# A change to a kernel

A Trainium2 kernel in Tile. Each change is traced through the code before it is run; then its result is given, and at the end why.

## The inputs

From the reference program:

~~~python
D_MODEL = 1024
BATCH = 1
SEQ = 1024
DEPTH = 2
GRID_W = 64
CTX_LEN = 256
HEAD_DIM = 64
A_HEADS = 8
A_KV_HEADS = 2
A_GROUP = A_HEADS // A_KV_HEADS
B_HEADS = 8
NA_ROWS = 8
NA_COLS = 16
Q_BLOCK = 128
ROPE_THETA = 10000.0
MLA_HEADS = 16
MLA_Q_LORA = 768
MLA_KV_LORA = 256
MLA_NOPE_DIM = 64
MLA_ROPE_DIM = 32
MLA_V_DIM = 64
D_FF = 2816
CONV_WIDTH = 3
N_MOD = 6
EPS = 1e-6
DEEPNORM_ALPHA = (2 * DEPTH) ** 0.25
DEEPNORM_BETA = (8 * DEPTH) ** -0.25
HEAD_SCALE = HEAD_DIM ** -0.5
MLA_SCALE = (MLA_NOPE_DIM + MLA_ROPE_DIM) ** -0.5
_A_Q = A_HEADS * HEAD_DIM
_A_KV = A_KV_HEADS * HEAD_DIM
_B_W = B_HEADS * HEAD_DIM
EVEN_IN_DIM = _A_Q + 2 * _A_KV + 3 * _B_W
EVEN_SPLITS = (_A_Q, _A_Q + _A_KV, _A_Q + 2 * _A_KV, _A_Q + 2 * _A_KV + _B_W, _A_Q + 2 * _A_KV + 2 * _B_W)
EVEN_OUT_DIM = (A_HEADS + B_HEADS) * HEAD_DIM
ODD_IN_DIM = MLA_Q_LORA + MLA_KV_LORA + MLA_ROPE_DIM
ODD_OUT_DIM = MLA_HEADS * MLA_V_DIM
kernel_name = 'hybrid_gqa_natten_mla_convglu_dit'
~~~

The reference program's inputs, by name, type and shape:

~~~text
x: float32 [1, 1024, 1024]
c: float32 [1, 1024]
ctx: float32 [1, 256, 1024]
c_ctx: float32 [1024]
l0_w_ada: float32 [1024, 6144]
l0_b_ada: float32 [6144]
l0_w_in: float32 [1024, 2304]
l0_q_gain: float32 [64]
l0_k_gain: float32 [64]
l0_rpb: float32 [8, 15, 31]
l0_w_out: float32 [1024, 1024]
l0_ln1_g: float32 [1024]
l0_ln1_b: float32 [1024]
l0_w_up: float32 [1024, 5632]
l0_conv_w: float32 [3, 2816]
l0_conv_b: float32 [2816]
l0_w_down: float32 [2816, 1024]
l0_ln2_g: float32 [1024]
l0_ln2_b: float32 [1024]
l1_w_ada: float32 [1024, 6144]
l1_b_ada: float32 [6144]
l1_w_in: float32 [1024, 1056]
l1_cq_gain: float32 [768]
l1_ckv_gain: float32 [256]
l1_w_uq: float32 [768, 1536]
l1_w_ukv: float32 [256, 2048]
l1_w_out: float32 [1024, 1024]
l1_ln1_g: float32 [1024]
l1_ln1_b: float32 [1024]
l1_w_up: float32 [1024, 5632]
l1_conv_w: float32 [3, 2816]
l1_conv_b: float32 [2816]
l1_w_down: float32 [2816, 1024]
l1_ln2_g: float32 [1024]
l1_ln2_b: float32 [1024]
~~~

## The kernel

This version passes the check below. Parts that the changes do not touch are left out, as marked.

~~~python
import heapq
import itertools
from contextlib import ExitStack
import concourse.bass as bass
import concourse.tile as tile
from concourse import mybir
from concourse.masks import make_identity
from concourse._compat import with_exitstack
F32 = mybir.dt.float32
F32R = mybir.dt.float32r
AF = mybir.ActivationFunctionType
ALU = mybir.AluOpType
AX = mybir.AxisListType
PSUM = bass.MemoryType.PSUM
DRAM = bass.MemoryType.DRAM
P = 128
D = 1024
KB = D // P
NX = 1024
NCTX = 256
NT = NX + NCTX
NTT = NT // P
# ... lines 23 to 26 left out
HEAD_SCALE = 0.125
# ... lines 28 to 30 left out
WINDOWS = (0, 8, 24, 32)
GQA_SCHED = {
    "period": 6.9, "sb": (-2.298, -2.26), "sa": (-1.989, -1.955), "m0": -1.631, "mx": -2.127, "mc": -1.747,
# ... lines 34 to 37 left out
NAT_SCHED = {
    "period": 4.1, "sb": (-2.129, -2.002), "sa": (-1.77, -1.658), "m0": -1.478, "mx": -1.975, "mc": -1.644,
# ... lines 40 to 43 left out
MLA_SCHED = {
    "period": 7.6, "sb": (-2.003, -1.947), "sa": (-1.783, -1.62), "m0": -1.211, "mx": -1.85, "mc": -1.583,
# ... lines 46 to 48 left out
def attention(tc, pa, pp, ident, mone, units, engines=("tensor", "scalar", "vector")):
# ... lines 50 to 54 left out
    def region(tag, sched):
# ... lines 56 to 62 left out
        return psum[:, 0 : sched["wide"]] if tag == "sa" else psum[:, 1536:2560]
    def plan_context(i, u, sched):
# ... lines 65 to 67 left out
        st = pa.tile([P, 3, 4], F32, name=f"st_{name}", tag="stc", bufs=2)
        scores, probs, tps, parts, avs = {}, {}, {}, {}, {}
        def score(h):
            ps = scores[h] = region("t", sched)
            passes = u["context"][h]["passes"]
            for j in range(2):
                for pi, (q, k) in enumerate(passes):
                    nc.tensor.matmul(
                        ps[:, j * 256 : j * 256 + 256], q[:, NX + j * P : NX + j * P + P], k[:, NX:NT],
                        start=pi == 0, stop=pi == len(passes) - 1,
                    )
        def maximum(h):
            nc.vector.reduce_max(
                st[:, 0, 2 * h : 2 * h + 2], scores[h].rearrange("p (j k) -> p j k", k=256), axis=AX.X, negate=True
            )
        def exponential(h):
            pt = probs[h] = pa.tile([P, 512], F32, name=f"p_{name}_{h}", tag="pc", bufs=2)
            for j in range(2):
                c = 2 * h + j
                nc.scalar.activation(
                    pt[:, j * 256 : j * 256 + 256], scores[h][:, j * 256 : j * 256 + 256], AF.Exp,
                    bias=st[:, 0, c : c + 1], scale=1.0, accum_out=st[:, 1, c : c + 1],
                )
            nc.gpsimd.tensor_tensor(
                st[:, 2, 2 * h : 2 * h + 2], st[:, 1, 2 * h : 2 * h + 2], mone[:, 0:2], ALU.pow
            )
            for j in range(2):
                x = pt[:, j * 256 : j * 256 + 256]
                nc.gpsimd.tensor_scalar(x, x, st[:, 2, 2 * h + j : 2 * h + j + 1], 0.0, op0=ALU.mult, op1=ALU.add)
        def transpose(h):
            tp = tps[h] = region("t", sched)
            for kt in range(2):
                for j in range(2):
                    o, c = (2 * kt + j) * P, j * 256 + kt * P
                    nc.tensor.transpose(tp[:, o : o + P], probs[h][:, c : c + P], ident)
            ph = pa.tile([P, 512], F32R, name=f"ph_{name}_{h}", tag="ph", bufs=5)
            pl = pa.tile([P, 512], F32R, name=f"pl_{name}_{h}", tag="pl", bufs=5)
            parts[h] = (ph, pl)
            nc.scalar.copy(ph, tp)
        def low(h):
            nc.vector.tensor_tensor(parts[h][1], tps[h], parts[h][0].bitcast(F32), ALU.subtract)
        def weighted(h):
            avs[h] = region("av", sched)
            for kt in range(2):
                for part, m in enumerate(parts[h]):
                    nc.tensor.matmul(
                        avs[h], u["context"][h]["v"][:, u["context"][h]["vc"] + kt, :],
                        m[:, kt * 256 : kt * 256 + 256], start=kt == 0 and part == 0, stop=kt == 1 and part == 1,
                    )
        def finish(h):
            tmp = pa.tile([64, 256], F32, name=f"avt_{name}_{h}", tag="avt", bufs=3)
            nc.scalar.copy(tmp, avs[h][64:128, :])
            nc.vector.tensor_add(u["y"][64 * h : 64 * h + 64, NX:NT], avs[h][0:64, :], tmp)
        for key, f in (("s", score), ("m", maximum), ("e", exponential), ("t", transpose), ("l", low)):
            for h in range(2):
                at(sc[key] + h * sc["d"], lambda f=f, h=h: f(h))
        gap = sched["av"] + 1 - sched["fin"]
        for n, f in enumerate((weighted, finish)):
            for h in range(2):
                at(sched["fin"] - 1 + (n + h + 1) * gap / 4, lambda f=f, h=h: f(h))
    def plan(i, u, sc):
        def at(t, f):
            heapq.heappush(ops, (i + sc["period"] * t, next(serial), f))
        name = u["name"]
        nq = 2
        win, bias = u.get("window", (None, None))
        nown = NTT - 2 if win is None else 16
# ... lines 135 to 174 stand in the diff
            for n, f in enumerate(lst):
                at(t0 + (t1 - t0) * n / len(lst), f)
        def probs(j):
            if pts[j] is None:
                pts[j] = pa.tile([P, NT], F32, name=f"p_{name}_{j}", tag="p", bufs=6)
            return pts[j]
        def source(j, n):
            bank, c0, w = segs[j][n]
            return u["s"][bank][:, c0 : c0 + w], sum(x[2] for x in segs[j][:n]), w
        def maximum(j, n):
            src, _, w = source(j, n)
            if bias is not None:
                nc.vector.tensor_tensor_reduce(
                    probs(j)[:, :w], src, bias[:, 384 * j : 384 * j + 640], -1.0, 3e38, ALU.add, ALU.min,
                    accum_out=st[:, j, 2:3],
                )
            elif len(segs[j]) == 1:
                nc.vector.reduce_max(st[:, j, 2:3], src, axis=AX.X, negate=True)
            else:
                nc.vector.reduce_max(st[:, j, n : n + 1], src, axis=AX.X)
        def both(j):
            nc.vector.tensor_scalar(
                st[:, j, 2:3], st[:, j, 0:1], st[:, j, 1:2], -1.0, op0=ALU.max, op1=ALU.mult
            )
        def exponential(j, n):
            src, o, w = source(j, n)
            pt = probs(j)[:, o : o + w]
            nc.scalar.activation(
                pt, src if bias is None else pt, AF.Exp, bias=st[:, j, 2:3], scale=1.0 if bias is None else -1.0,
                accum_out=st[:, j, 4 + n : 5 + n],
            )
        def normal(j):
            tot = st[:, j, 4:5]
            if len(segs[j]) == 2:
                tot = st[:, j, 6:7]
                nc.gpsimd.tensor_tensor(tot, st[:, j, 4:5], st[:, j, 5:6], ALU.add)
            nc.gpsimd.tensor_tensor(st[:, j, 7:8], tot, mone[:, 0:1], ALU.pow)
            for c in range(0, sum(x[2] for x in segs[j]), 640):
                pt = probs(j)[:, c : c + 640]
                nc.gpsimd.tensor_scalar(pt, pt, st[:, j, 7:8], 0.0, op0=ALU.mult, op1=ALU.add)
        for j in range(nq):
            for n in range(len(segs[j])):
                at(sc["m0" if j == 0 else "mx" if n == 0 else "mc"], lambda j=j, n=n: maximum(j, n))
                at(sc["e0" if j == 0 else "ex" if n == 0 else "ec"], lambda j=j, n=n: exponential(j, n))
            if len(segs[j]) == 2:
                at(max(sc["mx"], sc["mc"]) + 0.001, lambda j=j: both(j))
            at((max(sc["ex"], sc["ec"]) if j else sc["e0"]) + 0.001, lambda j=j: normal(j))
        blocks = {}
        for j in range(nq):
            if win is None:
                own, ctx0 = [(t, t * P) for t in range(8)], NX
            else:
                own = [(4 * win + j + t, 256 * j + t * P) for t in range(3)]
                ctx0 = 0 if j else 384
            for t, c in own + [(nown + t, ctx0 + t * P) for t in range(2)]:
                blocks.setdefault(t, []).append((j, c))
        groups, cur, w = [], [], 0
        for kt in sorted(blocks, key=lambda kt: (-len(blocks[kt]), kt)):
            bw = len(blocks[kt]) * P
            if w + bw > 512:
                groups.append((cur, w))
                cur, w = [], 0
            cur.append((kt, w, blocks[kt]))
            w += bw
        groups.append((cur, w))
# ... lines 240 to 243 left out
        def transpose(g):
# ... lines 245 to 250 left out
            ph = pa.tile([P, 512], F32R, name=f"ph_{nm}", tag="ph", bufs=5)
            pl = pa.tile([P, 512], F32R, name=f"pl_{nm}", tag="pl", bufs=5)
            parts[g] = (ph, pl)
            if g < ngp:
                raw = pa.tile([P, 512], F32, name=f"pr_{nm}", tag="pr", bufs=2)
# ... lines 256 to 266 left out
        def weighted(g):
# ... lines 268 to 270 left out
            for kt, off, bl in grp:
                bw = len(bl) * P
                q0 = bl[0][0] * P
                first = g == order[0] and kt == grp[0][0]
                last = g == order[-1] and kt == grp[-1][0]
                for part, m in enumerate(parts[g]):
                    nc.tensor.matmul(
                        u["av"][:, q0 : q0 + bw], u["v"][:, kt, :], m[:, off : off + bw],
                        start=first and part == 0, stop=last and part == 1, skip_group_check=True,
# ... lines 280 to 285 left out
        def finish():
            tmp = pa.tile([64, 256], F32, name=f"avt_{name}", tag="avt", bufs=3)
# ... lines 288 to 290 left out
            if "parts" in u:
                y = pa.tile([P, 256], F32, name=f"y_{name}", tag="ys", bufs=2)[r0 : r0 + 64]
# ... lines 293 to 299 left out
            dst = u["y"][r0 : r0 + 64, 0:NX]
            if win is None:
                dst = dst[:, u["qt"][0] * P : u["qt"][0] * P + 256]
            else:
                dst = dst.rearrange("p (r c) -> p r c", c=64)[:, :, 16 * win : 16 * win + 16]
                hi, lo = (a.rearrange("p (r c) -> p r c", c=16) for a in (hi, lo))
            nc.vector.tensor_add(dst, hi, lo)
# ... lines 307 to 309 left out
    with tc.manual_schedule(engines={getattr(nc, e).engine for e in engines}):
        early = pa.tile([P, 2], F32, name="early", tag="early", bufs=1)
        nc.scalar.activation(early, mone, AF.Exp)
        nxt, place = 0, 0
        while nxt < len(units) or ops:
            while nxt < len(units):
                sched, make = units[nxt]
                if ops and ops[0][0] < place + sched["period"] * (min(sched["sa"][0], sched["sb"][0]) - 0.01):
# ... lines 318 to 325 left out
def tile_hybrid_block(ctx: ExitStack, tc: tile.TileContext, *aps):
    nc = tc.nc
    A = dict(zip(_INS + _CONSTS, aps[:-1]))
# ... lines 329 to 332 left out
    def split_hi(dst, src, eng):
        if eng == "act":
            nc.scalar.copy(dst, src)
        elif eng == "dve":
            nc.vector.tensor_copy(dst, src)
        else:
            nc.gpsimd.tensor_scalar(dst, src, 1.0, 0.0, op0=ALU.mult, op1=ALU.add)
    def split_lo(dst, src, hi, eng):
        e = nc.vector if eng == "dve" else nc.gpsimd
        e.tensor_tensor(dst, src, hi.bitcast(F32), ALU.subtract)
# ... lines 343 to 349 left out
    dram = ctx.enter_context(tc.tile_pool(name="dram", bufs=1, space=DRAM))
# ... lines 351 to 373 left out
    def mod(l, c, j, m=None):
        a = mods[l][:, c, 8 * j : 8 * j + 8]
        return a if m is None else a[:, m : m + 1]
    def vec(l, name, m=None):
        o = {"g1": 0, "b1": 8, "g2": 16, "b2": 24, "w0": 32, "w1": 54, "w2": 76, "cb": 98}[name]
        n = 8 if o < 32 else 22
        a = vec_l[l][:, o : o + n]
        return a if m is None else a[:, m : m + 1]
    q_scr = [dram.tile([2, P, NT], F32, name=f"q_scr{i}") for i in range(8)]
    k_scr = [dram.tile([2, P, NT], F32, name=f"k_scr{i}") for i in range(5)]
    v_scr = dram.tile([NT, 10, P], F32, name="v_scr")
    y_scr = dram.tile([D, NT], F32, name="y_scr")
    x2_scr = dram.tile([D, NX], F32, name="x2_scr")
    q1_scr = [dram.tile([2, 256, NX], F32, name=f"q1_scr{i}") for i in range(4)]
    qr_scr = [dram.tile([2, P, NX], F32, name=f"qr_scr{i}") for i in range(4)]
    k1_scr = [dram.tile([2, 256, NT], F32, name=f"k1_scr{i}") for i in range(4)]
    v1_scr = [dram.tile([NT, 4, P], F32, name=f"v1_scr{i}") for i in range(4)]
    kr_scr = dram.tile([2, 32, NT], F32, name="kr_scr")
# ... lines 392 to 406 left out
    def ln_stats(src, pool, name):
        st = pool.tile([P, 2, 6], F32, name=f"st_{name}", tag="st", bufs=3)
        nc.vector.bn_stats(st[:, 0, :], src[:, 0:512])
        nc.vector.bn_stats(st[:, 1, :], src[:, 512:1024])
        mv = pool.tile([P, 2], F32, name=f"mv_{name}", tag="mv", bufs=3)
        nc.vector.bn_aggr(mv, st.rearrange("p a b -> p (a b)"))
# ... lines 413 to 421 left out
    wp = pw.enter_context(wait_pool("w0", "right"))
    def load_unit(w_ap, c0, n, name, pool_only=False):
        raw = wp.tile([P, KB, n], F32, name=f"wr_{name}", tag="wr", bufs=1)
        nc.sync.dma_start(raw, cols(w_ap[:, c0 : c0 + n]))
        def split():
            wh = wp.tile([P, KB, n], F32R, name=f"wh_{name}", tag="wh", bufs=2)
            wl = wp.tile([P, KB, n], F32R, name=f"wl_{name}", tag="wl", bufs=2)
            def steps():
                for i in range(0, KB, 2):
                    ks = slice(i, i + 2)
                    split_hi(wh[:, ks], raw[:, ks], "act")
                    split_lo(wl[:, ks], raw[:, ks], wh[:, ks], "pool" if pool_only or i % 4 == 0 else "dve")
# ... lines 434 to 436 left out
    def ada_piece(l, q, conds, ptile, tl):
# ... lines 438 to 455 left out
        def rows():
# ... lines 457 to 474 left out
        return column_sums(), rows()
# ... lines 476 to 490 left out
    with ExitStack() as es:
# ... lines 492 to 498 left out
        def ada_step(n):
            for rows in list(ada_late):
                if next(rows, 0) == 0:
                    ada_late.remove(rows)
            while n and (ada_state or ada_jobs):
                if not ada_state:
                    ada_state.append(
# ... lines 506 to 509 left out
                if next(ada_state[0][0], 0) == 0:
                    ada_late.append(ada_state.pop()[1])
# ... lines 512 to 561 left out
        def transposed_x(ci):
# ... lines 563 to 565 left out
            for k in range(KB):
# ... lines 567 to 571 left out
                dst = hT[ci][1][k]
                if k % 2:
                    nc.vector.tensor_copy(dst, pt[:, :cn])
                else:
                    nc.scalar.copy(dst, pt[:, :cn])
# ... lines 577 to 597 left out
            row = s0.tile([4, 512], F32, name=f"row_{b}", tag="row", bufs=2)
# ... lines 599 to 634 left out
        sums = [[psm(f"ps_f_{b}_{ci}") for ci in range(2)] for b in range(2)]
        short = pst("ps_f_2")
        for b in range(2):
            sums[b].append(short[:, b * 256 : b * 256 + 256])
        ada_block(1)
        for q in range(4):
            if q in (1, 2):
                ada_block(q + 1)
            for k in (2 * q, 2 * q + 1):
                for ci in range(3):
                    modulate(ci, k)
                for ci in range(3):
                    hh, hl = hT[ci]
                    for b in range(2):
                        f = slice(b * P, (b + 1) * P)
                        mvs = tiled(3, ci, hh[k]), tiled(3, ci, hl[k])
                        for i, (st, mv) in enumerate(three(wh[:, k, f], wl[:, k, f], *mvs)):
                            nc.tensor.matmul(
                                sums[b][ci] if ci == 2 else sums[b][ci].rearrange("p (b r c) -> p b r c", b=4, c=16),
                                st, mv, start=k == 0 and i == 0 and not (ci == 2 and b),
# ... lines 655 to 658 left out
        def load_vectors():
            for l in range(2):
# ... lines 661 to 668 left out
                vectors.append(r)
            perm_f = s1.tile([P, P], F32, name="perm_f", tag="t2", bufs=2)
            nc.sync.dma_start(perm_f, A["rot_perm"])
            vectors.append(perm_f)
# ... lines 673 to 683 left out
        def qk_tokens(ps, H, gi, t, name, done):
# ... lines 685 to 692 left out
            qn = s1.tile([P, 256], F32, name=f"qn_{name}", tag="qn", bufs=6)
            t1 = s1.tile([P, 256], F32, name=f"t1_{name}", tag="t1", bufs=2)
            t2 = s1.tile([P, 256], F32, name=f"t2_{name}", tag="t2", bufs=2)
            def scale():
                for h in range(H):
                    nc.vector.scalar_tensor_tensor(
                        qn[:, h * 64 : h * 64 + 64], ps[:, h * 64 : h * 64 + 64], ss[:, 2, h : h + 1], gbc[:, gi, :],
# ... lines 700 to 703 left out
                q3 = qn[:, :n].rearrange("p (h d) -> p h d", d=64)
                q4 = qn[:, :n].rearrange("p (h d e) -> p h d e", d=32, e=2)
# ... lines 706 to 716 left out
            def rotate():
                if t < 8:
                    nc.vector.tensor_add(qn[:, :n], t1[:, :n], t2[:, :n])
                done(qn)
            waiting.append([scale, rotate])
        waiting = []
        def step():
            ready, waiting[:] = list(waiting), []
            for w in ready:
                w.pop(0)()
                if w:
                    waiting.append(w)
# ... lines 729 to 750 left out
        def value_parts(dst, ps):
            src = ps.rearrange("p (h d) -> p h d", d=64)
            split_hi(dst[:, :, 0:64], src, "act")
            split_lo(dst[:, :, 64:128], src, dst[:, :, 0:64], "dve")
        silu_done = []
        def store_parts(ev, dst, c0, n):
            (nc.scalar if silu_done else nc.sync).dma_start(
                dst[:, :, c0 : c0 + n].rearrange("s c t -> c s t"), ev[:, :, :n].bitcast(F32)
            )
        def kv_handle(t, ps):
            vt = s1.tile([P, 2, P], F32R, name=f"vt_{t}", tag="vt", bufs=2)
            qk_tokens(ps[:, 0:128], 2, 1, t, f"k{t}", lambda qn: flush(t, qn, [k_scr[0]], "k"))
            value_parts(vt, ps[:, 128:256])
            nc.sync.dma_start(v_scr[t * P : (t + 1) * P, 0:2, :], vt.bitcast(F32))
        def flush(t, qn, dsts, name):
            for b, dst in enumerate(dsts):
# ... lines 767 to 770 left out
                nc.tensor.transpose(pt[:, (t % 4) * P : (t % 4 + 1) * P], qn[:, b * P : (b + 1) * P], ident)
                if t % 4 == 3 or t == NTT - 1:
                    n = (t % 4 + 1) * P
                    c0 = (t // 4) * 512
                    def parts(pt=pt, dst=dst, c0=c0, n=n, b=b):
# ... lines 776 to 778 left out
                        store_parts(ev, dst, c0, n)
                    waiting.append([parts])
        def feature_block(u, b, ci, ps):
            c0, cn = CHUNKS[ci]
            dst, sc = (q_scr[2 * u - 2 + b], HEAD_SCALE) if u < 5 else (k_scr[2 * u - 9 + b], 1.0)
# ... lines 784 to 788 left out
            store_parts(ev, dst, c0, cn)
# ... lines 790 to 801 left out
        for ui, u in list(enumerate(units))[1:]:
            wh, wl, split = loaded.pop(ui)
            run(split)
            if ui == 4:
                nc.vector.tensor_copy(silu_late, silu_c)
                silu_done.append(1)
# ... lines 808 to 810 left out
            if ui == 8:
                first = [
                    wp.tile([P, KB * 256], dt, name=f"first_{tag}", tag=tag, bufs=n)[:, :NT].bitcast(F32)
                    for tag, dt, n in (("wr", F32, 1), ("wh", F32R, 2), ("wl", F32R, 2))
                ]
                for s, r in enumerate((0, 64)):
                    nc.sync.dma_start(first[2][r : r + 64], q_scr[0][s, 0:64])
                for s in range(2):
                    for r in (0, 64):
                        nc.sync.dma_start(first[s][r : r + 64], k_scr[0][s, 0:64])
                first = [f.bitcast(F32R) for f in first]
            if u == 2:
                tok_unit(wh, wl, kv_handle, lambda: load_next(ui + 1))
            elif u < 2:
                def q_handle(t, ps, u=u):
                    qk_tokens(
                        ps, 4, 0, t, f"q{u}_{t}", lambda qn: flush(t, qn, [q_scr[2 * u], q_scr[2 * u + 1]], f"q{u}")
                    )
                tok_unit(wh, wl, q_handle, lambda: load_next(ui + 1))
            elif u >= 7:
                def v_handle(t, ps, u=u):
                    vt = s1.tile([P, 4, P], F32R, name=f"vn_{u}_{t}", tag="vn", bufs=2)
                    value_parts(vt, ps)
                    h0 = 2 + (u - 7) * 4
                    nc.scalar.dma_start(v_scr[t * P : (t + 1) * P, h0 : h0 + 4, :], vt.bitcast(F32))
                tok_unit(wh, wl, v_handle, lambda: load_next(ui + 1))
                assert ui < 8 or not (ada_late or ada_state or ada_jobs)
            else:
                for b in range(2):
                    for ci, (c0, cn) in enumerate(CHUNKS):
                        if b == 0 and ci == 1:
                            load_next(ui + 1)
                        split_step()
                        ps = pp.tile([P, 512], F32, name=f"ps_f{u}_{b}_{ci}", tag="mm", bufs=4)
                        hh, hl = hT[ci]
                        dst = ps[:, :cn]
                        if u == 4 and ci < 2:
                            dst = dst.rearrange("p (b r c) -> p b r c", b=4, c=16)
                        mm_acc(
                            dst,
                            [p3 for k in range(KB) for p3 in three(
                                wh[:, k, b * P : (b + 1) * P], wl[:, k, b * P : (b + 1) * P],
                                tiled(u, ci, hh[k]), tiled(u, ci, hl[k]))],
                        )
                        feature_block(u, b, ci, ps[:, :cn])
                        step()
                        ada_step(6 if cn == 512 else 4)
    manual.close()
    psA.close()
    pool_h.close()
    with pw, ExitStack() as es:
        pa = es.enter_context(wait_pool("att0", "left"))
        def load_v(h):
            v = pa.tile([P, 18, P], F32R, name=f"v_{h}", tag="v", bufs=2)
            if h < 2:
                nc.sync.dma_start(v[:, 0:NTT, :].bitcast(F32), v_scr[:, h, :].rearrange("(t p) c -> p t c", p=P))
                return v
            grid = v_scr[0:NX, h, :].rearrange("(g r c) d -> r c g d", r=4, c=64)
            for w, w0 in enumerate(WINDOWS):
                for r in range(4):
                    nc.sync.dma_start(
                        v[32 * r : 32 * r + 32, 4 * w : 4 * w + 4, :].bitcast(F32), grid[r, w0 : w0 + 32]
                    )
            nc.sync.dma_start(v[:, 16:18, :].bitcast(F32), v_scr[NX:NT, h, :].rearrange("(t p) c -> p t c", p=P))
            return v
        def load_k(src, h, name):
            k = pa.tile([P, 2, NT], F32R, name=f"k_{name}", tag="k", bufs=3)
            for r in (0, 64):
                nc.sync.dma_start(
                    k[r : r + 64].bitcast(F32), src[:, 64 * h : 64 * h + 64, :].rearrange("s d t -> d s t")
                )
            return k[:, 0, :], k[:, 1, :]
        def load_q(src, h, name):
# ... lines 884 to 890 stand in the diff
                tb = pa.tile([P, 3, 1024], F32, name=f"bias_{s}")
                nc.gpsimd.memset(tb[:, :, 384:640], 0.0)
                tables.append(tb)
        def load_bias(h):
            tb = tables[h % 2]
            for j in range(2):
                nc.sync.dma_start(tb[:, :, 640 * j : 640 * j + 384], A["l0_rpb"][h, j].rearrange("t p k -> p t k"))
            return [tb[:, (0, 1, 1, 2)[w], :] for w in range(4)]
        state = {}
        def y_done(pair, yt, qp):
            if qp == 3:
                nc.gpsimd.dma_start(y_scr[pair * P : (pair + 1) * P, :], yt)
        def prep(hd):
            if hd > 15 or hd in state:
                return
# ... lines 906 to 912 stand in the diff
                st["k"], st["v"] = state[f"ka{g}"], state[f"va{g}"]
                if hd == 2:
                    make_tables()
            else:
                b = hd - 8
                pr, j = b // 2, b % 2
                st["k"] = load_k(k_scr[1 + pr], j, f"b{b}")
                st["q"] = load_q(q_scr[4 + pr], j, f"b{b}")
                st["bias"] = load_bias(b)
                st["v"] = load_v(2 + b)
            if hd % 2 == 0:
                state["y", hd // 2] = wp.tile([P, NT], F32, name=f"y_{hd // 2}", tag="wl", bufs=2)
            state[hd] = st
        def unit(hd, qp):
            def make():
                prep(hd)
                if qp == 1:
                    prep(hd + 1)
# ... lines 931 to 937 stand in the diff
                    u["done"] = lambda: y_done(hd // 2, state["y", hd // 2], qp)
                if hd >= 8:
                    u["qt"], u["window"] = [qp, 4 + qp], (qp, st["bias"][qp])
                return u
            return make
        def context(hd):
            def make():
# ... lines 945 to 951 stand in the diff
        for hd in range(16):
            sched = GQA_SCHED if hd < 8 else NAT_SCHED
            for qp in range(4):
                units.append((sched, unit(hd, qp)))
                if hd % 2 and qp == 0:
                    units.append((sched, context(hd)))
        with wait_pool("psB", space=PSUM) as pp:
            attention(tc, pa, pp, ident, mone, units)
    def derived(l, pool):
        ncond = 2 if l == 0 else 1
        t = pool.tile([P, 2 + 2 * ncond, 8], F32, name=f"der1_{l}")
        nc.vector.tensor_scalar(t[:, 0, :], vec(l, "g1"), ALPHA, None, op0=ALU.mult)
        nc.vector.tensor_scalar(t[:, 1, :], vec(l, "b1"), ALPHA, None, op0=ALU.mult)
        for c in range(ncond):
            nc.vector.tensor_tensor(t[:, 2 + 2 * c, :], vec(l, "g1"), mod(l, c, 4), ALU.mult)
            nc.vector.tensor_tensor(t[:, 3 + 2 * c, :], vec(l, "b1"), mod(l, c, 4), ALU.mult)
            nc.vector.tensor_tensor(t[:, 3 + 2 * c, :], t[:, 3 + 2 * c, :], mod(l, c, 3), ALU.add)
        return t
    def groups_of(n, size=3):
        return [range(i, min(i + size, n)) for i in range(0, n, size)]
    SLOTS = (
        {"fw": 8, "fr": 2, "aw": 2, "c5": 5, "aa": 2, "ax": 3, "b1": 2},
        {"fw": 10, "fr": 3, "aw": 2, "c5": 8, "aa": 4, "xr": 2, "b1": 4},
    )
    def layer_tail(l, after, kept=None):
        chunks = CHUNKS if l == 0 else CHUNKS[:2]
        nt = NT if l == 0 else NX
        wide = 1536 if l == 0 else 1024
        es_t = ExitStack()
        T = es_t.enter_context(wait_pool(f"tail{l}", "left"))
        pp = es_t.enter_context(wait_pool(f"psT{l}", space=PSUM))
        def tl(tag, shape, name, dt=F32):
            if tag in placed:
                return placed.pop(tag)
            return T.tile([P] + list(shape), dt, name=name, tag=tag, bufs=SLOTS[l][tag])
        placed = {}
        def place(*tags):
            shapes = {"fr": (KB, P), "fw": (KB, P), "aw": (2, 512), "c5": (D,), "aa": (512,), "ax": (512,), "xr": (512,)}
            for tag in tags:
                first = tl(tag, shapes[tag], f"{tag}{l}_first", F32R if tag == "fw" else F32)
                placed[tag] = first
        def ps3(name):
            return pp.tile([P, wide], F32, name=name, tag="w3", bufs=2)
        def ps1(name):
            return pp.tile([P, 512], F32, name=name, tag="b1", bufs=SLOTS[l]["b1"])
        def feature_tile(ci, name):
            n = chunks[ci][1]
            return T.tile([P, n], F32, name=name, tag=f"acc{n}", bufs=16 if n == 512 else 8)
        def chunk_tiles(kind, ci):
            n = chunks[ci][1]
            tag = "a16" if n == 512 else "a8"
            return tuple(
                (kept[0] if kept else T).tile(
                    [P, KB, n], F32R, name=f"{kind}{l}_{ci}{s}", tag=tag, bufs=4 if n == 512 else 2
# ... lines 1006 to 1020 left out
        def load_w(src, name, shape=(KB, P), eng=("pool", "pool")):
# ... lines 1022 to 1039 left out
        def load_wo(ci, m):
            first = ci == 0 and m == 0
            wo.append(
                load_w(
                    cols(A[f"l{l}_w_out"][:, m * P : (m + 1) * P]), f"o{l}_{ci}_{m}",
                    eng=("act" if first else "pool", "dve" if m % 2 or first else "pool"),
# ... lines 1046 to 1071 left out
        def normalise(ci, j, name, residual=None, tag="c5", later=None):
            z = tl(tag, (D,), f"z{name}_{ci}_{j}")
            for half in range(2):
# ... lines 1075 to 1080 left out
                if residual is None:
# ... lines 1082 to 1088 left out
            if later is not None:
                later.append((mv, rs))
# ... lines 1091 to 1096 left out
        def back(ci, zs, name, scales, dst, residual):
            c0, cn = chunks[ci]
            hh, hl = dst
            for m in range(KB):
# ... lines 1101 to 1108 left out
                if residual is not None:
# ... lines 1110 to 1112 left out
        def ln1(ci):
# ... lines 1114 to 1116 left out
            for j in range(cn // P):
                xt = None
                if l == 0:
                    xt = tl("aw", (D,), f"xk_{ci}_{j}")
                    r0 = c0 + j * P
                    nc.sync.dma_start(xt, x2d[r0 : r0 + P, :] if ci < 2 else ctx2d[r0 - NX : r0 - NX + P, :])
                zs.append(normalise(ci, j, f"a{l}", xt))
# ... lines 1124 to 1142 left out
        def conv(f, g):
            cv = tl("c5", (nt,), f"cv{l}_{f}")
            nc.scalar.activation(cv, g[:, :nt], AF.Identity, bias=vec(l, "cb", f), scale=vec(l, "w1", f))
            for s0, s1 in ((0, NX), (NX, NT))[: 2 if l == 0 else 1]:
                nc.vector.scalar_tensor_tensor(
                    cv[:, s0 + 1 : s1], g[:, s0 : s1 - 1], vec(l, "w0", f), cv[:, s0 + 1 : s1],
# ... lines 1149 to 1178 left out
        def last_down(rs, ci, o=0, n=None):
# ... lines 1180 to 1183 left out
            for ms in groups_of(KB, wide // w):
# ... lines 1185 to 1192 left out
                for i, m in enumerate(ms):
                    src, gate, dst = ps[:, i * w : i * w + n], mod(l, ci // 2, 5, m), acc[m][ci][:, o : o + n]
                    if i == 2 and w == 512:
                        t = tl("ax", (512,), f"pdt{l}_{ci}_{o}_{m}_{len(rs)}")
                        nc.scalar.activation(t[:, :n], src, AF.Copy, scale=gate)
                        nc.gpsimd.tensor_tensor(dst, t[:, :n], dst, ALU.add)
                    else:
                        nc.vector.scalar_tensor_tensor(dst, src, gate, dst, op0=ALU.mult, op1=ALU.add)
# ... lines 1201 to 1213 left out
        prev = rows = None
        for f in range(NF):
            g = up(f, 0, order)
            end = f == NF - 1
            if prev is not None and not end:
# ... lines 1219 to 1221 left out
            last, prev = prev, glu(f, cv, v)
            if end:
                left = [last, prev]
            if rows is not None:
                run(rows)
                rows = None
            if l == 0 and f < 16:
                sums, rows = ada_piece(1, f % 12, (f // 12,), ps1, tl)
# ... lines 1230 to 1232 left out
        K = {"l": l, "T": T, "tl": tl, "ps3": ps3, "ps1": ps1, "acc": acc, "chunks": chunks,
             "chunk_tiles": chunk_tiles, "feature_tile": feature_tile, "normalise": normalise, "back": back,
             "load_w": load_w, "last_down": lambda ci, which=slice(0, 2), **kw: last_down(left[which], ci, **kw)}
        after(K)
        es_t.close()
    def layer1_head(K):
# ... lines 1239 to 1247 left out
        def ln2(ci):
# ... lines 1249 to 1251 left out
            for j in range(cn // P):
                yield
                zs.append(K["normalise"](ci, j, "b", tag=("aw", "aw", "c5", "fw")[j] if ci == 0 else "c5"))
# ... lines 1255 to 1266 left out
        def load_tables():
            for nm, d in (("sin", sinT), ("cos", cosT)):
                d[0] = tl("aw", (NX,), f"{nm}T")
                nc.sync.dma_start(d[0], A[f"{nm}_t"])
        raw_c, sums = {}, {}
        def w_in(cis, g):
            width = (P, P, P if g < 2 else 32)
            ws = []
            for b in range(3):
                n = width[b]
                c0 = (3 * g + b) * P
                ws.append(
# ... lines 1279 to 1310 left out
        def rotary_key(ci, src):
            c0, cn = CHUNKS[ci]
            kr = tl("ax", (512,), f"kr_{ci}")[0:32, :cn]
            nc.scalar.copy(kr, src)
            if ci < 2:
                run(rotate(kr, slice(c0, c0 + cn), 32, f"k{ci}"))
            for n in range(2):
                part = tl("ax", (512,), f"krp_{ci}_{n}", F32R)[0:32, :cn]
                if n == 0:
                    kh = part
                    split_hi(kh, kr, "act")
                else:
                    split_lo(part, kr, kh, "dve")
                nc.sync.dma_start(kr_scr[n, :, c0 : c0 + cn], part.bitcast(F32))
# ... lines 1325 to 1375 left out
        def store_parts(ps, dst, n, name):
            for c0 in range(0, n, 512):
# ... lines 1378 to 1383 left out
                for s, part in enumerate((hi, lo)):
                    nc.sync.dma_start(dst[s, :, c0 : c0 + cn], part.bitcast(F32))
        def up_k(g, wh, wl):
            for b in range(2):
# ... lines 1388 to 1396 left out
                store_parts(ps, k1_scr[g][:, b * P : (b + 1) * P, :], NT, f"kev_{g}_{b}")
# ... lines 1398 to 1430 left out
        def up_q(g):
            hi = [tl("fw", (6, P), f"uqh_{g}_{b}", F32R) for b in range(3)]
            lo = [tl("c5", (6, P), f"uql_{g}_{b}", F32R) for b in range(3)]
            for kk in range(3):
# ... lines 1435 to 1440 left out
                ks = slice(2 * kk, 2 * kk + 2)
                for b in range(3):
# ... lines 1443 to 1446 left out
                    dh, dl = [w[b][:, ks].rearrange("p k (h d) -> p k h d", d=d) for w in (hi, lo)]
# ... lines 1448 to 1458 left out
            raw = tl("c5", (NX,), f"qev_{g}")
            nc.scalar.copy(raw, block(2)[:, :NX])
            yield
            halves = [slice(ci * 512, ci * 512 + 512) for ci in range(2)]
            turns = [rotate(raw[:, tok], tok, P, f"q{g}_{ci}") for ci, tok in enumerate(halves)]
            for turn in turns:
                next(turn)
            store_parts(block(0), q1_scr[g][:, 0:P, :], NX, f"qev_{g}_0")
            yield
            for turn in turns:
                run(turn)
            store_parts(raw, qr_scr[g], NX, f"qev_{g}_2")
            store_parts(block(1), q1_scr[g][:, P : 2 * P, :], NX, f"qev_{g}_1")
        down = K["last_down"]
        run(down(0, slice(0, 1)))
        run(down(0, slice(1, 2)))
        weave(ln2(0), itertools.chain(down(1), down(2)), "aabaabbabbb")
        run(ln2(1))
        load_tables()
        for g in (2, 0, 1):
            w_in((0,), g)
        run(ln2(2))
        norms = [rms(0, 6, 2), rms(0, 0, 6)]
        for n in norms:
            next(n)
        w_in((1, 2), 2)
        for n in norms:
            run(n)
        norms = [rms(1, 6, 2), rms(2, 6, 2)]
        for n in norms:
            next(n)
        w_in((1, 2), 0)
        for n in norms:
            run(n)
        norms = [None, rms(1, 0, 6)]
        w_in((1, 2), 1)
        next(norms[1])
        kv = up_kv(0)
        for _ in range(2):
            next(kv)
        run(norms[1])
        weave(up_q(0), kv, "")
        for g in range(1, 4):
            weave(up_q(g), up_kv(g), "babababa" if g < 3 else "bbababa")
    layer_tail(0, layer1_head)
    keep = ExitStack()
    py = keep.enter_context(wait_pool("y1", "right"))
    y1 = [
        tuple(py.tile([P, KB, 512], F32R, name=f"y1_{ci}{s}", tag="a16", bufs=4) for s in "hl") for ci in range(2)
    ]
    with ExitStack() as es:
        pa = es.enter_context(wait_pool("att1", "left"))
        pk = es.enter_context(wait_pool("att1k", "right"))
        pf = es.enter_context(wait_pool("att1f", "right"))
        pp = es.enter_context(wait_pool("psH", space=PSUM))
        state1 = {}
        def prep1(hd):
# ... lines 1516 to 1530 stand in the diff
            def make():
                prep1(hd)
# ... lines 1533 to 1542 stand in the diff
            return make
        units = [(MLA_SCHED, unit1(hd, qp)) for hd in range(16) for qp in range(4)]
        attention(tc, pa, pp, ident, mone, units)
    def finish(K):
        T = K["T"]
        gb = T.tile([P, 2, D], F32, name="gb_last")
        nc.sync.dma_start(gb[:, 0, :], A["l1_ln2_g"].rearrange("(o d) -> o d", o=1).broadcast_to([P, D]))
        nc.sync.dma_start(gb[:, 1, :], A["l1_ln2_b"].rearrange("(o d) -> o d", o=1).broadcast_to([P, D]))
        for ci, o, n in ((0, 0, 512), (1, 0, 512)):
            run(K["last_down"](ci, o=o, n=n))
            for j0 in range(o // P, (o + n) // P, 2):
                later = []
                zs = [K["normalise"](ci, j, "c", later=later) for j in (j0, j0 + 1)]
                for j, z in enumerate(zs):
                    mv, rs = later[j]
                    nc.vector.scalar_tensor_tensor(z, z, mv[:, 0:1], gb[:, 0, :], op0=ALU.subtract, op1=ALU.mult)
                    if j and ci:
                        nc.vector.scalar_tensor_tensor(z, z, rs[:, 0:1], gb[:, 1, :], op0=ALU.mult, op1=ALU.add)
                    else:
                        nc.scalar.mul(z, z, rs[:, 0:1])
                        nc.gpsimd.tensor_tensor(z, z, gb[:, 1, :], ALU.add)
                    t = 4 * ci + j0 + j
                    nc.sync.dma_start(out[t * P : (t + 1) * P, :], z)
    layer_tail(1, finish, (py, y1))
    keep.close()
_INS = [
    "x", "c", "ctx", "c_ctx",
    "l0_w_ada", "l0_b_ada", "l0_w_in", "l0_q_gain", "l0_k_gain", "l0_rpb", "l0_w_out", "l0_ln1_g", "l0_ln1_b",
    "l0_w_up", "l0_conv_w", "l0_conv_b", "l0_w_down", "l0_ln2_g", "l0_ln2_b",
    "l1_w_ada", "l1_b_ada", "l1_w_in", "l1_cq_gain", "l1_ckv_gain", "l1_w_uq", "l1_w_ukv", "l1_w_out",
    "l1_ln1_g", "l1_ln1_b", "l1_w_up", "l1_conv_w", "l1_conv_b", "l1_w_down", "l1_ln2_g", "l1_ln2_b",
]
_CONSTS = ["cos_q", "sin_q", "cos_r", "sin_r", "cos_t", "sin_t", "rot_perm"]
_OUTS = [((1024, 1024), "float32")]
def _constants(np):
    def rope(rot):
        pos = np.arange(NX)
        rows = (pos // 64).astype(np.float32)
        cols = (pos % 64).astype(np.float32)
        half = rot // 2
        inv = np.float32(10000.0) ** (-np.arange(0, half, 2, dtype=np.float32) / np.float32(half))
        ang = np.concatenate([rows[:, None] * inv, cols[:, None] * inv], axis=-1).astype(np.float32)
        cos = np.repeat(np.cos(ang.astype(np.float64)), 2, axis=1).astype(np.float32)
        sin = np.repeat(np.sin(ang.astype(np.float64)), 2, axis=1).astype(np.float32)
        return cos, sin
    sign = np.array([-1.0, 1.0], np.float32)
    cos_q, sin_q = rope(64)
    cos_r, sin_r = rope(32)
    perm = np.zeros((P, P), np.float32)
    for i in range(0, P, 2):
        perm[i + 1, i] = -1.0
        perm[i, i + 1] = 1.0
    return {
        "cos_q": cos_q, "sin_q": sin_q * np.tile(sign, 32), "cos_r": cos_r, "sin_r": sin_r * np.tile(sign, 16),
        "cos_t": np.ascontiguousarray(np.tile(cos_r.T, (4, 1))), "sin_t": np.ascontiguousarray(np.tile(sin_r.T, (4, 1))),
        "rot_perm": perm,
    }
def _laid_out(np, inputs):
    arrays = {n: np.ascontiguousarray(inputs[n]) for n in _INS}
    arrays["x"] = arrays["x"].reshape(NX, D)
    arrays["ctx"] = arrays["ctx"].reshape(NCTX, D)
    start = np.clip(np.arange(64) - 8, 0, 48)
    bias = np.full((8, 2, 3, P, 384), NEG, np.float32)
    for j in range(2):
        qr, kr = 8 * j + np.arange(8), 4 * j + np.arange(12)
        rs = np.clip(qr - 4, 0, 8)[:, None]
        row_ok = (kr >= rs) & (kr < rs + 8)
        row = kr[None] - qr[:, None] + 7
        for t, w in enumerate((0, 1, 3)):
            qc, kc = 16 * w + np.arange(16), WINDOWS[w] + np.arange(32)
            col_ok = (kc >= start[qc][:, None]) & (kc < start[qc][:, None] + 16)
            col = kc[None] - qc[:, None] + 15
# ... lines 1615 to 1620 left out
def kernel(**inputs):
# ... lines 1622 to 1628 left out
    for name, a in _laid_out(_np, inputs).items():
        arrays[f"in_{name}_dram"] = a
        args.append(nc.dram_tensor(f"in_{name}_dram", a.shape, _mybir.dt.from_np(a.dtype), kind="ExternalInput").ap())
    for i, (shape, dtype) in enumerate(_OUTS):
        dt = _mybir.dt.from_np(_np.dtype(dtype))
        args.append(nc.dram_tensor(f"out_{i}_dram", shape, dt, kind="ExternalOutput").ap())
# ... lines 1635 to 1637 left out
    return r.results[0]["out_0_dram"].reshape(1, NX, D)
~~~

## The check

Each version is built for the chip and then run in the instruction-level simulator with its race detector on. The run must end, and the outputs must be finite and agree with the reference within bounds. A version can fail by a data race, a semaphore race, a deadlock, NaN or inf, wrong values, a read of memory that it has not written, or a refusal by the build. The simulator fills memory that was never written with NaN and refuses most reads of bytes that still belong to an earlier tile. Tile gives a tile its slot at its first write; tiles of one tag take their slots in the order in which the code first writes them, while other ready work may be reordered; a deadlock over slots is found when the kernel is built. The race detector takes semaphore waits and drains, with what follows from them, as order. Queue order serves between TensorE's matmuls and transposes, except in the row-tile case below; on another engine it does not order a compute instruction's write after an earlier compute instruction's read, whatever the distance. It also counts as data races, when nothing orders them, two engines on one PSUM bank and 32-partition quadrant, reads included; two matmuls from different row tiles of one tiling mode into one bank and quadrant; and two Pool instructions in which different Q7 cores both read or both write the same 16 partitions, the cores being counted from each operand's start partition. A wait on an engine's compute instruction covers its earlier compute instructions. Most reads of SBUF or PSUM bytes last written under another tensor's name are refused, padding included.

## Change 1, to the kernel above

~~~diff
--- before.py
+++ after.py
@@ -135,40 +135,46 @@
         u["s"] = {}
         st = pa.tile([P, 2, 8], F32, name=f"st_{name}", tag="st", bufs=6)
         pts = [None] * nq
-        def seg(when, bank, c, k0, w, j, rows=None):
+        def seg(bank, c, k0, w, j, n0, rows=None):
             qc = slice(u["qt"][j] * P, u["qt"][j] * P + P)
-            lst = []
+            lst, thin = [], []
             while w:
                 e = min(c + w, (c // 512 + 1) * 512)
-                def go(c=c, e=e, k0=k0):
+                n = n0 + len(lst)
+                def keys(k, c=c, e=e, k0=k0):
+                    if rows is None:
+                        return k[:, k0 : k0 + e - c]
+                    w0 = WINDOWS[win]
+                    return k[:, 0:NX].rearrange("p (r c) -> p r c", c=64)[:, rows : rows + 12, w0 : w0 + 32]
+                def go(c=c, e=e, keys=keys):
                     if bank not in u["s"]:
                         u["s"][bank] = region(bank, sc)
                     for pi, (q, k) in enumerate(u["passes"]):
-                        if rows is None:
-                            ks = k[:, k0 : k0 + e - c]
-                        else:
-                            w0 = WINDOWS[win]
-                            ks = k[:, 0:NX].rearrange("p (r c) -> p r c", c=64)[:, rows : rows + 12, w0 : w0 + 32]
-                        nc.tensor.matmul(
-                            u["s"][bank][:, c:e], q[:, qc], ks, start=pi == 0, stop=pi == len(u["passes"]) - 1
-                        )
+                        nc.tensor.matmul(u["s"][bank][:, c:e], q[:, qc], keys(k), start=pi == 0, stop=False)
+                def last(c=c, e=e, keys=keys, n=n):
+                    q, k = u["thin"][n % len(u["thin"])]
+                    nc.tensor.matmul(u["s"][bank][:, c:e], q[:, qc], keys(k), start=False, stop=True)
                 lst.append(go)
+                thin.append(last)
                 w -= e - c
                 k0 += e - c
                 c = e
-            when.extend(lst)
-        la, lb = [], []
+            return lst, thin
+        def beside(*pieces):
+            full, thin = zip(*pieces)
+            full, thin = sum(full, []), sum(thin, [])
+            def rest():
+                for f in thin:
+                    f()
+            return [*full, rest]
         if win is None:
-            seg(la, "sa", 0, 0, 1024, 0)
-            seg(la, "sa", 1024, NX, 256, 0)
-            seg(la, "sa", 1280, NX, 256, 1)
-            seg(lb, "sb", 0, 0, 1024, 1)
+            la = beside(seg("sa", 0, 0, 1024, 0, 0), seg("sa", 1024, NX, 256, 0, 2))
+            la += beside(seg("sa", 1280, NX, 256, 1, 2))
+            lb = beside(seg("sb", 0, 0, 1024, 1, 0))
             segs = [[("sa", 0, 1280)], [("sb", 0, 1024), ("sa", 1280, 256)]]
         else:
-            seg(la, "sa", 128, 0, 384, 0, rows=0)
-            seg(la, "sa", 512, NX, 256, 0)
-            seg(lb, "sb", 256, NX, 256, 1)
-            seg(lb, "sb", 512, 0, 384, 1, rows=4)
+            la = beside(seg("sa", 128, 0, 384, 0, 0, rows=0), seg("sa", 512, NX, 256, 0, 1))
+            lb = beside(seg("sb", 256, NX, 256, 1, 0), seg("sb", 512, 0, 384, 1, 1, rows=4))
             segs = [[("sa", 128, 640)], [("sb", 256, 640)]]
         for key, lst in (("sa", la), ("sb", lb)):
             t0, t1 = sc[key]
@@ -884,7 +890,11 @@
             q = pa.tile([P, NT], F32R, name=f"q_{name}", tag="q", bufs=3)
             for s, r in enumerate((0, 64)):
                 nc.sync.dma_start(q[r : r + 64].bitcast(F32), src[s, 64 * h : 64 * h + 64, :])
-            return q
+            return q, load_low(src, h, name)
+        def load_low(src, h, name):
+            ql = pa.tile([P, NT], F32R, name=f"ql_{name}", tag="ql", bufs=3)
+            nc.sync.dma_start(ql[64:P].bitcast(F32), src[0, 64 * h : 64 * h + 64, :])
+            return ql
         tables = []
         def make_tables():
             for s in range(2):
@@ -906,7 +916,9 @@
             st = {}
             if hd < 8:
                 g = hd // 4
-                st["q"] = load_q(q_scr[hd // 2], hd % 2, f"a{hd}") if hd else first[2]
+                st["q"] = (
+                    load_q(q_scr[hd // 2], hd % 2, f"a{hd}") if hd else (first[2], load_low(q_scr[0], 0, "a0"))
+                )
                 if hd % 4 == 0:
                     state[f"ka{g}"] = load_k(k_scr[0], g, f"a{g}") if hd else first[:2]
                     state[f"va{g}"] = load_v(g)
@@ -931,7 +943,8 @@
                 st = state[hd]
                 u = {
                     "name": f"{hd}_{qp}", "qt": [2 * qp, 2 * qp + 1], "half": hd % 2, "v": st["v"],
-                    "passes": [(st["q"], st["k"][0]), (st["q"], st["k"][1])],
+                    "passes": [(st["q"][0], st["k"][0])],
+                    "thin": [(st["q"][0][0:64], st["k"][1][0:64]), (st["q"][1][64:P], st["k"][1][64:P])],
                     "y": state["y", hd // 2],
                 }
                 if hd % 2:
@@ -945,7 +958,7 @@
                 heads = []
                 for h in (hd - 1, hd):
                     st = state[h]
-                    heads.append({"passes": [(st["q"], st["k"][0]), (st["q"], st["k"][1])], "v": st["v"], "vc": 8 if h < 8 else 16})
+                    heads.append({"passes": [(st["q"][0], st["k"][0]), (st["q"][0], st["k"][1])], "v": st["v"], "vc": 8 if h < 8 else 16})
                 return {"name": f"c{hd}", "context": heads, "y": state["y", hd // 2]}
             return make
         units = []
@@ -1516,15 +1529,23 @@
             if hd > 15 or hd in state1:
                 return
             g, j = hd // 4, hd % 4
-            pool, load = (pk, nc.sync) if hd else (pf, nc.gpsimd)
+            pool, load = pk if hd % 2 else pf, nc.sync if hd else nc.gpsimd
             v = (pa if hd else pf).tile([P, NTT, P], F32R, name=f"v1_{hd}", tag="v", bufs=3 if hd else 1)
-            q = pool.tile([96, 2, NX], F32R, name=f"q1_{hd}", tag="q", bufs=2 if hd else 1)
-            k = pool.tile([96, 2, NT], F32R, name=f"k1_{hd}", tag="k", bufs=2 if hd else 1)
+            q = pool.tile([P, 3, NX], F32R, name=f"q1_{hd}", tag="q", bufs=1)
+            k = pool.tile([P, 3, NT], F32R, name=f"k1_{hd}", tag="k", bufs=1)
+            nope, rope = slice(64 * j, 64 * j + 64), slice(32 * j, 32 * j + 32)
+            qn, qr, kn, kr = (
+                a.rearrange("s d t -> d s t")
+                for a in (q1_scr[g][:, nope], qr_scr[g][:, rope], k1_scr[g][:, nope], kr_scr)
+            )
             for dst, src in (
-                (q[0:64], q1_scr[g][:, 64 * j : 64 * j + 64]), (q[64:96], qr_scr[g][:, 32 * j : 32 * j + 32]),
-                (k[0:64], k1_scr[g][:, 64 * j : 64 * j + 64]), (k[64:96], kr_scr),
+                *((q[0:64, i], qn[:, 0]) for i in range(2)), *((q[64:96, i], qr[:, 0]) for i in range(2)),
+                (q[96:P, 0], qr[:, 1]), (q[96:P, 1], qn[0:32, 1]),
+                (k[0:64, 0:2], kn), (k[64:96, 0:2], kr), (k[96:P, 0], kr[:, 0]), (k[96:P, 1], kn[0:32, 0]),
+                *((q[r : r + 32, 2], qn[32:64, 1]) for r in range(0, P, 32)),
+                *((k[r : r + 32, 2], kn[32:64, 0]) for r in range(0, P, 32)),
             ):
-                load.dma_start(dst.bitcast(F32), src.rearrange("s d t -> d s t"))
+                load.dma_start(dst.bitcast(F32), src)
             load.dma_start(v.bitcast(F32), v1_scr[g][:, j, :].rearrange("(t p) c -> p t c", p=P))
             state1[hd] = (k, q, v)
         def unit1(hd, qp):
@@ -1533,10 +1554,10 @@
                 if qp == 1:
                     prep1(hd + 1)
                 k, q, v = state1[hd]
-                kh, kl, qh, ql = k[:, 0, :], k[:, 1, :], q[:, 0, :], q[:, 1, :]
                 u = {
                     "name": f"m{hd}_{qp}", "qt": [2 * qp, 2 * qp + 1], "half": hd % 2, "v": v,
-                    "passes": [(qh, kh), (qh, kl), (ql, kh)],
+                    "passes": [(q[:, i, :], k[:, i, :]) for i in range(2)],
+                    "thin": [(q[r : r + 32, 2, :], k[r : r + 32, 2, :]) for r in range(0, P, 32)],
                 }
                 u["parts"] = [t[:, hd // 2, qp % 2 * 256 : qp % 2 * 256 + 256] for t in y1[qp // 2]]
                 return u
~~~

### Trace

1. Hunks.
- `seg`/`beside`: each 512-bounded score piece gets full passes (`start=pi == 0, stop=False`) plus one `last` matmul from `u["thin"][n % len]`; `rest` issues the thin matmuls back to back. PSUM regions `sa`, `sb`.
- `load_q` returns `(q, ql)`; new tag `ql`, bufs 3, only partitions 64:128 written.
- `prep` head 0: `first[2]` plus `load_low(q_scr[0], 0, "a0")`.
- Layer-0 unit: one full pass, two 64-row thin passes.
- Context heads use `st["q"][0]`, with the same passes as before.
- `prep1`: q and k become `[P,3,·]`, bufs 1, pool `pk` for odd heads and `pf` for even heads; 18 DMAs.
- `unit1`: two full passes, four 32-row thin options.

2. Layer-0 arithmetic. `q` holds hi in rows 0:64 and lo in rows 64:128; `k[:,s]` is duplicated in both halves. The full pass gives qh·kh + ql·kh. Thin 0 is q[0:64]·kl[0:64] = qh·kl. Thin 1 is `ql[64:P]`, loaded from `src[0,...]` = hi, times kl[64:128] = qh·kl. Only lo·lo is dropped. For head 0, `first[1]` has kl in both halves (`for r in (0, 64)`). Both operands of each thin start at the same partition, and the unwritten `ql[0:64]` is never an operand.

3. MLA arithmetic. Pass 0: rows 0:64 qn_h·kn_h, rows 64:96 qr_h·kr_h, rows 96:128 qr_l·kr_h (`q[96:P,0]=qr[:,1]`, `k[96:P,0]=kr[:,0]`). Pass 1: qn_h·kn_l, qr_h·kr_l, and qn_l[0:32]·kn_h[0:32]. Thin: qn_l[32:64]·kn_h[32:64] in every row group. Together these are hh + hl + lh over all 96 dims. All three planes of q and k are written on all 128 partitions. Shapes match: `k[0:64,0:2]` against `kn` [64,2,1280], and `k[64:96,0:2]` against `kr` [32,2,1280]. Starts 0/32/64/96 are the tile positions that the Trainium skill, "TensorE: Matmul & The Clock Gate", lists.

4. Banks, non-window case, taking `sa` at column 0 of `psum` and `sb` at `psum[:,1536:2560]`, with 512 fp32 per bank. The allocation of `psum` is left out.
- First `beside`: A [0:512] bank 0, n=0; B [512:1024] bank 1, n=1; C [1024:1280] bank 2, n=2 (`lst` is empty, so n=n0).
- Second `beside`: D [1280:1536] bank 2, n=2.
- `lb`: bank 3, n=0; bank 4, n=1.

5. Does D's `start=True` clear the written-bits of C before C's thin pass? The order in `la` is goA, goB, goC, rest(A,B,C), goD, rest(D), at rising times `t0 + (t1-t0)*n/6`. C's thin pass is issued before goD, so C is complete first. The separate `la += beside(...)` closes this. A and B sit in other banks, so the starts of goB and goC leave them alone.

6. Do different row tiles of one mode hit one bank within a unit? In GQA, n%2 gives A rows 0:64 to bank 0, B rows 64:128 to bank 1, C rows 0:64 to bank 2, D rows 0:64 to bank 2, and sb rows 0:64 to bank 3 and rows 64:128 to bank 4. In MLA, n%4 gives A tile 0, B tile 32, C and D both tile 64, and sb tiles 0 and 32. In the window case, sa [128:512] is bank 0 with n=0, [512:768] is bank 1 with n=1, sb [256:512] is bank 3 with n=0, and [512:896] is bank 4 with n=1. Each bank sees one row tile per mode, which is the purpose of `n0=2` for both C and D.

7. Across units: within each phase the bank-to-tile map is constant. At GQA→NAT, banks 0, 1, 3 and 4 keep 0:64, 64:128, 0:64 and 64:128. If `region` alternated between two areas, the relative offsets would keep the same map. The MLA call uses a separate PSUM pool.

8. Is order lost between full-array and thin matmuls on the same bytes? The check says queue order serves TensorE instructions "except across row tiles" and names as a race row tiles "of one tiling mode". goA (128 rows) and lastA (64 or 32 rows) are of different modes, and both write the same bytes of one tile, so Tile records the dependency. The Trainium skill, "PSUM — Partial Sum Buffer", states that matmuls start and complete in program order. The less tidy pair is thin C to [1024:1280] followed by full goD to [1280:1536]: one bank, different modes, disjoint columns. By the stated rule this is not a counted race. The transposes and `av` matmuls are full-array and use other regions.

9. Accumulation flags. Groups A, B and C are open together, but in distinct banks. Each has one start, and the stop falls on its thin pass. `weighted` carries `skip_group_check=True` and the score matmuls do not. Each score group writes one fixed address range and shares no bank with another open group. The group check is not printed, and no verdict rests on it.

10. Readers. GQA: sa spans (-1.989,-1.955) and m0 = -1.631; sb's last item is at -2.298+0.038·2/3 ≈ -2.273, before mx = -2.127. NAT: sb ends before -2.002 and mx = -1.975. MLA: sb ends before -1.947 and mx = -1.85; sa ends before -1.62, before mc = -1.583 and m0 = -1.211. Every `rest` precedes its `maximum`, and it follows a `go` that sets `u["s"][bank]`.

11. Slots. `ql` is created with `q` in the same call with bufs 3. Head 0 adds one `ql` tile where `q` used `first[2]`. Its readers are that head's units only, since context uses `[0]`. Tile h+3 needs head h finished, which happened long before. In MLA, odd heads rotate in one `pk` slot and even heads in one `pf` slot. `prep1(hd+1)` at unit (hd,1) needs head hd-1's scores complete, and those are issued earlier on TensorE. At hd=2 the load is on `nc.sync`, waiting on head 0's matmuls, which depend on nothing later in the sync queue. At hd=15, `prep1(16)` returns. No cycle forms. In `pf`, tag `v` stays at bufs 1 for head 0 alone.

12. Space per partition. Layer 0 gains 3×5120 = 15360 B. MLA before: `pk` 2×8192 + 2×10240 = 36864 and `pf` q+k 18432, total 55296. After: each pool holds 12288+15360 = 27648, total 55296, unchanged. In att0 the visible tags are pc 4096, ph+pl 20480, p 30720, pr 4096, avt 3072, v 18432, k 30720, q 15360, tables 24576 and ql 15360, total 166912. Adding `wp` at 8192+16384+16384 = 40960 gives 207872, against about 212992 usable, leaving 5120 B. Small `st`, `stc` and `early` tiles and the persistent constants (ident 512 B, mods, vec) must fit there. Those constants are left out, so the sum cannot be closed; the known ones are about 3 KB.

13. Weighing. The arithmetic, written-bits, row-tile-to-bank map and slot rotation all close on printed lines. The riskiest new access is goD into bank 2 directly after thin C. It is closed by `seg("sa", 1280, NX, 256, 1, 2)` in its own `beside`, with the same row tile as C. The remaining exposure is the thin SBUF margin of step 12, then the mixed-mode pair of step 8. A pass is forecast.

Verdict before the run: it passes the check (chance of passing: 66 in 100).

### Result

The version passed the check. It also gave the right result on a Trainium2 chip.

## Why change 1 passed

A near version failed with a data race:

~~~text
PsumBankConflict: PSUM bank conflict (core 0): PE WRITE(psum_3973) and the earlier PE WRITE(psum_3973) both use PSUM bank 2, partitions 0-31, and nothing orders them: the earlier instruction is PE instruction #2097 and engine PE is only synchronized with PE instructions through #2087. PSUM collision: two Tensor Engine matmuls from different row tiles (stationary operands at SBUF partitions 0 and 64, tiling mode 64x128) write the same PSUM bank quadrant (partitions 0-127 and 0-127) without ordering. The PE array runs different row tiles of one tiling mode concurrently; on trn2 this is NRT error 1004 (PSUM_COLLISION) at 4 or more fp32 columns per matmul and silently wrong sums at 1-2 columns.
[cut]
~~~

From that version to this one:

~~~diff
--- before.py
+++ after.py
@@ -170,5 +170,5 @@
         if win is None:
             la = beside(seg("sa", 0, 0, 1024, 0, 0), seg("sa", 1024, NX, 256, 0, 2))
-            la += beside(seg("sa", 1280, NX, 256, 1, 3))
+            la += beside(seg("sa", 1280, NX, 256, 1, 2))
             lb = beside(seg("sb", 0, 0, 1024, 1, 0))
             segs = [[("sa", 0, 1280)], [("sb", 0, 1024), ("sa", 1280, 256)]]
~~~

The change could most easily have broken in PSUM bank 2. `seg("sa", 1024, NX, 256, 0, 2)` and `seg("sa", 1280, NX, 256, 1, 2)` write columns 1024:1280 and 1280:1536, which share one 512-column bank. Each ends with a thin matmul taken from `u["thin"][n % len(u["thin"])]`.

With `n0` = 2 in both, layer 0 picks 2 % 2 = 0, rows 0:64, twice. MLA picks 2 % 4 = 2, rows 64:96, twice. The bank sees one row tile per tiling mode.

The near version passed 3. Then 3 % 2 = 1 picks `st["q"][1][64:P]`, so bank 2 is written from stationary partitions 0 and 64 in mode 64x128, as the message says. The pair is likely these two thin matmuls. If so, the full matmul issued between them did not order them. In MLA, 3 % 4 would give rows 96:128 against 64:96 (not run).

The rule comes from the check and the message: different row tiles of one tiling mode may not write one bank and quadrant without a wait or an explicit drain. The Trainium skill, "PSUM — Partial Sum Buffer", agrees and reports error 1004 at four or more fp32 columns.

The separate `la += beside(...)` issues the first piece's thin pass before the second piece's `start=True` clears the bank's written-bits.

The trace in hindsight. Step 6 decided it: it mapped row tiles to banks and read `n0=2` as keeping both bank-2 pieces on one tile, the line the near version broke.

Steps 4, 6 and 7 rested on the left-out `psum` allocation; the message's bank 2 fits columns 1024:1536. Step 8's "Tile records the dependency" has no printed line behind it; queue order carries that step. Step 12's "about 3 KB" was a guess.

The build settles the SBUF margin of step 12. The simulator raised nothing on the mixed-mode pair of step 8, and the chip run gave the right result.

To carry over. When full-array matmuls are replaced by partial-row ones chosen by an index, list for every PSUM bank the start partition of each stationary operand that writes it. Two pieces that share a bank and quadrant must use the same row tile of a mode unless a wait or an explicit drain stands between them, and the first group must finish before the second one's `start=True`.
